# A change to a kernel

A Trainium2 kernel in Tile. Each change is traced through the code before it is run; then its result is given, and at the end why.

## The inputs

From the reference program:

~~~python
D_MODEL = 1024
BATCH = 1
SEQ = 512
DEPTH = 2
N_MIXERS = 3
N_SSD_LAYERS = (DEPTH + 2) // N_MIXERS
N_S5_LAYERS = (DEPTH + 1) // N_MIXERS
N_DSA_LAYERS = DEPTH // N_MIXERS
NORM_EPS = 1e-6
FFN_DIM = 2816
SSD_INNER = 2 * D_MODEL
SSD_HEAD_DIM = 64
SSD_HEADS = SSD_INNER // SSD_HEAD_DIM
SSD_GROUPS = 8
SSD_HEADS_PER_GROUP = SSD_HEADS // SSD_GROUPS
SSD_STATE = 128
SSD_CONV = 4
SSD_CONV_DIM = SSD_INNER + 2 * SSD_GROUPS * SSD_STATE
SSD_PROJ = SSD_INNER + SSD_CONV_DIM + SSD_HEADS
SCAN_CHUNK_MAX = 256
S5_GROUP_WIDTH = 16
S5_GROUPS = D_MODEL // S5_GROUP_WIDTH
S5_STATE = 64
ATTN_HEADS = 16
ATTN_HEAD_DIM = D_MODEL // ATTN_HEADS
IDX_HEADS = 8
IDX_DIM = 64
TOPK_MAX = 256
QUERY_BLOCK = 128
ROPE_THETA = 10000.0
DSA_Q = ATTN_HEADS * ATTN_HEAD_DIM
DSA_PROJ = DSA_SPLITS[-1] + IDX_HEADS
kernel_name = "hybrid_ssd_s5_dsa_macaron"
~~~

The reference program's inputs, by name, type and shape:

~~~text
x: float32 [1, 512, 1024]
ffn1_norm: float32 [2, 1024]
ffn1_w_in: float32 [2, 1024, 5632]
ffn1_w_out: float32 [2, 2816, 1024]
mix_norm: float32 [2, 1024]
ffn2_norm: float32 [2, 1024]
ffn2_w_in: float32 [2, 1024, 5632]
ffn2_w_out: float32 [2, 2816, 1024]
ssd_in_proj: float32 [1, 1024, 6176]
ssd_conv_w: float32 [1, 4, 4096]
ssd_conv_b: float32 [1, 4096]
ssd_dt_bias: float32 [1, 32]
ssd_a_log: float32 [1, 32]
ssd_d: float32 [1, 32]
ssd_gate_norm: float32 [1, 2048]
ssd_out_proj: float32 [1, 2048, 1024]
s5_b_re: float32 [1, 64, 64, 16]
s5_b_im: float32 [1, 64, 64, 16]
s5_c_re: float32 [1, 64, 16, 64]
s5_c_im: float32 [1, 64, 16, 64]
s5_lam_re: float32 [1, 64, 64]
s5_lam_im: float32 [1, 64, 64]
s5_log_step: float32 [1, 64]
s5_d: float32 [1, 1024]
s5_glu_w: float32 [1, 1024, 2048]
s5_glu_b: float32 [1, 2048]
dsa_in_proj: float32 [0, 1024, 1736]
dsa_out_proj: float32 [0, 1024, 1024]
final_norm: float32 [1024]
~~~

## The kernel

This version passes the check below. Parts that the changes do not touch are left out, as marked.

~~~python
import math
from contextlib import ExitStack
import concourse.bass as bass
import concourse.tile as tile
from concourse import mybir
from concourse.masks import make_identity
from concourse._compat import with_exitstack
F32 = mybir.dt.float32
F32R = mybir.dt.float32r
I32 = mybir.dt.int32
AF = mybir.ActivationFunctionType
OP = mybir.AluOpType
AX = mybir.AxisListType
T = 512
D = 1024
KD = 8
FF = 2816
FT = 22
PARTS = ((0, 8), (8, 15), (15, 22))
NG = 8
EPS = 1e-6
MAGIC = 12582912.0
MAN = {mybir.EngineType.PE}
STAGES = ["f1_0", "ssd", "f2_0", "f1_1", "s5", "f2_1"]
@with_exitstack
def trunk_kernel(ctx, tc, x, ffn1_norm, ffn1_w_in, ffn1_w_out, mix_norm, ffn2_norm, ffn2_w_in, ffn2_w_out,
# ... lines 27 to 30 left out
    V, S, G, PE = nc.vector, nc.scalar, nc.gpsimd, nc.tensor
    const = ctx.enter_context(tc.tile_pool(name="const", bufs=1))
    wpool = ctx.enter_context(tc.tile_pool(name="wpool", bufs=3))
    hpool = ctx.enter_context(tc.tile_pool(name="hpool", bufs=8))
    work = ctx.enter_context(tc.tile_pool(name="work", bufs=2))
    psum = ctx.enter_context(tc.tile_pool(name="psum", bufs=4, space=bass.MemoryType.PSUM))
    dram = ctx.enter_context(tc.tile_pool(name="dram", bufs=1, space=bass.MemoryType.DRAM))
    def mm_ps():
        return psum.tile([128, 512], F32, tag="mm", name="mm", bufs=4)
    def aux_ps():
        return psum.tile([128, 512], F32, tag="aux", name="aux", bufs=4)
    def paced(dst, src):
        tc.keep_in_program_order(nc.sync.dma_start(dst, src))
    def rows_ap(src, r0, n, w=128):
        return bass.AP(tensor=src.tensor, offset=src.offset + r0 * w, ap=[[w, n], [1, w]])
    ident = const.tile([128, 128], F32, name="ident")
    make_identity(nc, ident)
    ones = const.tile([128, 128], F32, name="ones")
    V.memset(ones, 1.0)
    kmask = const.tile([128, 16], F32, name="kmask")
    qres = const.tile([128, 8], F32, name="qres")
    qsel = const.tile([128, 128], F32, name="qsel")
    def masks():
        V.tensor_reduce(kmask, ident.rearrange("p (k q) -> p k q", q=8), axis=AX.X, op=OP.add)
        V.tensor_reduce(qres, ident.rearrange("p (k q) -> p q k", q=8), axis=AX.X, op=OP.add)
        V.tensor_copy(qsel.rearrange("p (c q) -> p c q", q=8), qres[:, None, :].to_broadcast([128, 16, 8]))
    xT = [const.tile([128, T], F32, name=f"xT{d}") for d in range(KD)]
    pre_es, xin_es = ExitStack(), ExitStack()
    pre = pre_es.enter_context(tc.tile_pool(name="pre0", bufs=2))
    xin = xin_es.enter_context(tc.tile_pool(name="xin", bufs=1))
    xt4 = xin.tile([128, 4, D], F32, name="xt4")
    def x_in(j, eng):
        js = slice(j * 256, j * 256 + 256)
        tc.keep_in_program_order(eng.dma_start(xt4[:, :, js], x[0].rearrange("(t p) d -> p t d", p=128)[:, :, js]))
    vrow = [xin.tile([n, 128], F32, name=f"vrow{i}") for i, n in enumerate((104, 128, 18, 16))]
    cols = [const.tile([128, v.shape[0]], F32, name=f"cols{i}") for i, v in enumerate(vrow)]
    C = {"f1": (3, 0), "cw": (1, 0), "sd": (2, 0), "dtb": (2, 16), "al": (2, 17)}
    def cols_of(i):
        n = vrow[i].shape[0]
        p = aux_ps()
        PE.transpose(p[:, :n], vrow[i], ident[0:n, 0:n])
        V.tensor_copy(cols[i], p[:, :n])
    tc.keep_in_program_order(nc.scalar.dma_start(vrow[3], rows_ap(ffn1_norm, 0, 16)))
    x_in(0, nc.sync)
    warm = const.tile([128, 1], F32, name="warm")
    r = 0
    for nm, src, n in (("mix", mix_norm, 16), ("f2", ffn2_norm, 16), ("fin", final_norm, 8),
                       ("gn", ssd_gate_norm, 16), ("cb", ssd_conv_b, 32), ("gb", s5_glu_b, 16)):
# ... lines 79 to 82 left out
    sdr = xin.tile([16, 2], F32, name="sdr")
    G.dma_start(sdr, rows_ap(ssd_d, 0, 16, 2))
    for i, src in enumerate((ssd_dt_bias, ssd_a_log)):
        G.dma_start(vrow[2][16 + i:17 + i].rearrange("a (q h) -> a q h", q=4),
                    bass.AP(tensor=src.tensor, offset=src.offset, ap=[[32, 1], [0, 4], [1, 32]]))
    def late_cols():
        V.tensor_copy(vrow[2][0:16].rearrange("a (h p) -> a h p", p=64), sdr[:, :, None].to_broadcast([16, 2, 64]))
        for i in range(3):
            cols_of(i)
    def col(nm, j=0, n=1):
        i, r0 = C[nm]
        return cols[i][:, r0 + j:r0 + j + n]
    def both(*fs):
        return lambda: [f() for f in fs]
    def newton_rsqrt(ps4, n, scale):
        v = work.tile([128, 16], F32, name="nw_v")[:, :n]
        hv = work.tile([128, 16], F32, name="nw_h")[:, :n]
        y = work.tile([128, 16], F32, name="nw_y")[:, :n]
        a = work.tile([128, 16], F32, name="nw_a")[:, :n]
        V.tensor_scalar(v, ps4, scale, EPS, op0=OP.mult, op1=OP.add)
        V.tensor_scalar(hv, v, -0.5, None, op0=OP.mult)
        V.tensor_scalar(a.bitcast(I32), v.bitcast(I32), 1, None, op0=OP.logical_shift_right)
        V.tensor_scalar(y.bitcast(I32), a.bitcast(I32), -1, 0x5f3759df, op0=OP.mult, op1=OP.add)
        for _ in range(3):
# ... lines 107 to 109 left out
        return y
    def compact_sum(accs, p=None, first=True, last=True):
        p = p or aux_ps()
        for i, acc in enumerate(accs):
            for c in range(4):
                for q in range(4):
                    PE.matmul(p[q * 32:(q + 1) * 32, c:c + 1], acc[:, c * 128 + q * 32:c * 128 + q * 32 + 32],
                              ones[:, 0:1], start=first and i == 0 and c == 0, stop=last and i == len(accs) - 1,
                              skip_group_check=True)
        return p
    def bcast_rows(y4):
        p = aux_ps()
        for c in range(4):
            PE.transpose(p[:, c * 128:(c + 1) * 128], y4[:, c:c + 1].to_broadcast([128, 128]), ident)
        return p
    class Prep:
        def __init__(self, kind, gain, sink=None):
            self.kind, self.gain, self.sink = kind, gain, sink
            self.H, self.L = [None] * KD, [None] * KD
            self.acc = None
            self.later = []
        def square(self, d):
            sq = work.tile([128, T], F32, name="sq")
            S.activation(sq, xT[d], AF.Square)
            if d == 0:
                self.acc = work.tile([128, T], F32, name="acc", bufs=1)
                V.tensor_copy(self.acc, sq)
            elif d < KD - 1:
                V.tensor_tensor(self.acc, self.acc, sq, op=OP.add)
            else:
                self.sq = sq
        def take(self, d):
            g = col(self.gain[0], self.gain[1] + d)
            if self.kind == "hilo":
                h = hpool.tile([128, T], F32R, name="hH")
                S.activation(h, xT[d], AF.Copy, scale=g)
                lo = hpool.tile([128, T], F32R, name="hL")
                V.scalar_tensor_tensor(lo, xT[d], g, h.bitcast(F32), op0=OP.mult, op1=OP.subtract)
                self.H[d], self.L[d] = h, lo
                self.square(d)
            else:
                self.square(d)
                self.later.append(self.sink(d, g))
        def sums(self):
            self.ps = compact_sum([self.acc, self.sq])
        def flush(self):
            while self.later:
                self.later.pop(0)()
        def finish(self):
            self.y4 = newton_rsqrt(self.ps[:, 0:4], 4, 1.0 / D)
            if self.kind == "hilo":
                self.rbc = work.tile([128, T], F32, name="rbc")
                S.copy(self.rbc, bcast_rows(self.y4))
    def fetch_w(src, kt, eng=None):
        st = wpool.tile([128, KD, 128], F32, name="wst", bufs=4)[:, :kt]
        i = (eng or nc.sync).dma_start(st, src.rearrange("(k p) c -> p k c", p=128))
        return st, i
    def load_w(src, kt, eng=None):
        return split_w(fetch_w(src, kt, eng)[0], kt)
    def split_w(st, kt):
        hi = wpool.tile([128, KD, 128], F32R, name="whi", bufs=3)[:, :kt]
        S.copy(hi, st)
        lo = wpool.tile([128, KD, 128], F32R, name="wlo", bufs=3)[:, :kt]
        V.tensor_tensor(lo, st, hi.bitcast(F32), op=OP.subtract)
        return hi, lo
    def proj(ps, w, H, L, first=True, last=True):
        hi, lo = w
        n = len(H)
        for k in range(n):
            PE.matmul(ps, hi[:, k], H[k], start=first and k == 0, stop=False)
            PE.matmul(ps, hi[:, k], L[k], start=False, stop=False)
            PE.matmul(ps, lo[:, k], H[k], start=False, stop=last and k == n - 1)
    def ffn(pr, w_in, w_out, nxt, fill=(), ready=(), done=(), pad=0):
        fill, ready, done = list(fill), list(ready), list(done)
        def pop():
            if fill:
                fill.pop(0)()
        with tc.tile_pool(name="ffn", bufs=2) as fp:
            if pad:
                fp.tile([128, pad // 4], F32, name="pad", bufs=1)
            for a, b in PARTS:
                AH, AL = [], []
                for f in range(a, b):
                    if done:
                        pg, pu = done.pop(0)
                    else:
                        pg, pu = mm_ps(), mm_ps()
                        wg = ready.pop(0) if ready else load_w(w_in[:, f * 128:(f + 1) * 128], KD)
                        proj(pg, wg, pr.H, pr.L)
                        if f == 0:
                            pr.sums()
                        wu = ready.pop(0) if ready else load_w(w_in[:, FF + f * 128:FF + (f + 1) * 128], KD)
                        proj(pu, wu, pr.H, pr.L)
                        if f == 0:
                            pr.finish()
                    gt = fp.tile([128, T], F32, name="gt")
                    V.tensor_tensor(gt, pg, pr.rbc, op=OP.mult)
                    S.activation(gt, gt, AF.Silu)
                    up = fp.tile([128, T], F32, name="up")
                    V.tensor_tensor(up, pu, pr.rbc, op=OP.mult)
                    V.tensor_tensor(up, up, gt, op=OP.mult)
                    ah = fp.tile([128, T], F32R, name="ah", bufs=8)
                    S.copy(ah, up)
                    al = fp.tile([128, T], F32R, name="al", bufs=8)
                    V.tensor_tensor(al, up, ah.bitcast(F32), op=OP.subtract)
                    AH.append(ah)
                    AL.append(al)
                    pop()
                for d in range(KD):
                    po = mm_ps()
                    proj(po, load_w(w_out[a * 128:b * 128, d * 128:(d + 1) * 128], b - a), AH, AL)
                    V.scalar_tensor_tensor(xT[d], po, 0.5, xT[d], op0=OP.mult, op1=OP.add)
                    if b == FT:
                        nxt.flush()
                        nxt.take(d)
                    pop()
            while fill:
                fill.pop(0)()
        nxt.flush()
        if nxt.kind != "hilo":
            nxt.sums()
            nxt.finish()
    def ssd(pr, nxt):
        w_in, w_out = ssd_in_proj[0], ssd_out_proj[0]
        with ExitStack() as es:
            sc = es.enter_context(tc.tile_pool(name="ssdc", bufs=1))
            sp = es.enter_context(tc.tile_pool(name="ssd", bufs=2))
            sp.tile([128, 24], F32, name="pad", bufs=1)
            def dec2():
                m = sp.tile([128, 2, T], F32, name="dec")
                return m[:, 0], m[:, 1]
            wd = wpool.tile([128, KD, 128], F32, name="wst", bufs=4)
            nc.sync.dma_start(wd[:, :, 0:32], w_in[:, 6144:6176].rearrange("(k p) c -> p k c", p=128))
            for q in range(1, 4):
                G.tensor_copy(wd[:, :, q * 32:(q + 1) * 32], wd[:, :, 0:32])
            pd = mm_ps()
            proj(pd, split_w(wd, KD), pr.H, pr.L)
            pr.sums()
            pf = mm_ps()
            proj(pf, load_w(w_in[:, 4096:4224], KD), pr.H, pr.L)
            pr.finish()
            v = sp.tile([128, T], F32, name="y")
            V.tensor_tensor(v, pd, pr.rbc, op=OP.mult)
            V.tensor_scalar(v, v, col("dtb"), None, op0=OP.add)
            ax, ex = dec2()
            V.scalar_tensor_tensor(ax, v, -1.0, v, op0=OP.mult, op1=OP.max)
            S.activation(ex, ax, AF.Exp, scale=-1.0)
            w1 = sp.tile([128, T], F32, name="cv")
            V.tensor_scalar(w1, ex, 1.0, None, op0=OP.add)
            ln = sp.tile([128, T], F32, name="y")
            S.activation(ln, w1, AF.Ln)
            rw, dt = dec2()
            S.activation(rw, ln, AF.Exp, scale=-1.0)
            V.scalar_tensor_tensor(w1, w1, -1.0, ex, op0=OP.add, op1=OP.subtract)
            V.tensor_tensor(w1, w1, rw, op=OP.mult)
            V.scalar_tensor_tensor(dt, v, 0.0, ln, op0=OP.max, op1=OP.add)
            V.tensor_tensor(dt, dt, w1, op=OP.subtract)
            acol = sc.tile([128, 1], F32, name="acol")
            S.activation(acol, col("al"), AF.Exp)
            V.tensor_scalar(acol, acol, -1.0, None, op0=OP.mult)
            dA = sp.tile([128, T], F32, name="y")
            V.tensor_scalar(dA, dt, acol, None, op0=OP.mult)
            rst = sp.tile([128, 4, 128], F32, tag="cb", name="rst", bufs=1)
            V.memset(rst, 1.0)
            V.memset(rst[:, :, 0:1], 0.0)
            cs = sp.tile([128, T], F32, name="y")
            V.tensor_tensor_scan(cs, rst.rearrange("p a b -> p (a b)"), dA, 0.0, op0=OP.mult, op1=OP.add)
            cse = sc.tile([128, 4], F32, name="cse")
            V.tensor_copy(cse, cs[:, 127::128])
            ew = sp.tile([128, T], F32, name="cv")
# ... lines 280 to 282 left out
            dce = sc.tile([128, 4], F32, name="dce")
# ... lines 284 to 288 left out
            tok = sc.tile([128, 4, 128], F32, name="tok")
            d_cs = dram.tile([32, T], F32, name="d_cs")
            nc.sync.dma_start(d_cs, cs[0:32])
            def cs_rows(dst, h, parts):
                n = dst.shape[-1]
                G.dma_start(dst, bass.AP(tensor=d_cs.tensor, offset=d_cs.offset + h * T + T - n,
                                         ap=[[0, parts]] + [[T, k] for k in dst.shape[1:-1]] + [[1, n]]))
            dd = sp.tile([32, 4, 32], F32, name="dd", bufs=1)
            V.tensor_tensor(dd, ident[0:32, None, 0:32].to_broadcast([32, 4, 32]),
                            dce[0:32, :, None].to_broadcast([32, 4, 32]), op=OP.mult)
            decS = sc.tile([128, 4, 32], F32, name="decS")
            def dt_tok():
                ptk = aux_ps()
                for c in range(4):
                    PE.transpose(ptk[:, c * 128:(c + 1) * 128], pack[:, c * 128:(c + 1) * 128], ident)
                V.tensor_copy(tok.rearrange("p a b -> p (a b)"), ptk)
                pds = aux_ps()
                PE.matmul(pds[:, :128], ones[0:32], dd.rearrange("p a b -> p (a b)"), start=True, stop=True)
                V.tensor_copy(decS.rearrange("p a b -> p (a b)"), pds[:, :128])
            def conv(ct):
# ... lines 309 to 316 left out
                cv = sp.tile([128, T], F32, name="cv")
# ... lines 318 to 322 left out
            def silu(cv, ct, nm):
                o = sp.tile([128, T], F32, name=nm)
                S.activation(o, cv, AF.Silu, bias=col("cb", ct))
                return o
            raws = [sc.tile([128, T + 4], F32, name=f"raw{i}") for i in range(2)]
            for raw in raws:
                V.memset(raw[:, 0:4], 0.0)
            YH, YL = [None] * 16, [None] * 16
            pend = []
            def pop():
                if pend:
                    pend.pop(0)()
            def out_rows(a, b, last=False):
                for d in range(KD):
                    po = mm_ps()
                    proj(po, load_w(w_out[a * 128:b * 128, d * 128:(d + 1) * 128], b - a), YH[a:b], YL[a:b])
                    V.tensor_tensor(xT[d], po, xT[d], op=OP.add)
                    if last:
                        nxt.take(d)
                    pop()
            def gate(ct, nm):
                p = mm_ps()
                proj(p, load_w(w_in[:, ct * 128:(ct + 1) * 128], KD), pr.H, pr.L)
                z = sp.tile([128, T], F32, name="cv")
                V.tensor_tensor(z, p, pr.rbc, op=OP.mult)
                sz = sp.tile([128, T], F32, name=nm)
                S.activation(sz, z, AF.Silu)
                return sz
            def scan(g, BT, CT, XS, SZ):
                st = {}
                def head():
# ... lines 354 to 357 left out
                    st["cb"] = sp.tile([128, T], F32, name="cb", bufs=1)
                    S.copy(st["cb"], pcb)
                    dtx = sp.tile([128, 4, 256], F32, name="dtx", bufs=1)
                    wx = sp.tile([128, 3, 256], F32, name="wx", bufs=1)
# ... lines 362 to 377 left out
                    btok = sp.tile([128, 384], F32, name="btok", bufs=1)
                    S.copy(btok, pbt[:, :384])
                    st["dtx"], st["wx"], st["bt"] = dtx, wx, btok
                def states():
                    SS = [None] * 4
# ... lines 383 to 386 left out
                    for c in range(3):
                        sn = sp.tile([128, 256], F32, name=f"st{c + 1}", bufs=1)
# ... lines 389 to 398 left out
                def rows(e):
                    h = 4 * g + 2 * e
                    m = sp.tile([128, 2, T], F32, name="dec")
                    cs_rows(m, h, 128)
                    ecs = sp.tile([128, T], F32, name="ecs")
                    for hh in range(2):
                        cs_rows(ecs[hh * 64:hh * 64 + 64, 128:], h + hh, 64)
                    G.affine_select(out=m.rearrange("p h (c t) -> p (h c) t", c=4),
                                    in_=m.rearrange("p h (c t) -> p (h c) t", c=4), compare_op=OP.is_ge, fill=-1e30,
                                    base=0, pattern=[[0, 8], [1, 128]], channel_multiplier=-1)
                    st["M", e], st["ecs", e] = m, ecs
                def exps(e):
                    m = st["M", e]
                    for hh in range(2):
                        h = 4 * g + 2 * e + hh
                        for c in range(4):
                            s = slice(c * 128, (c + 1) * 128)
                            tc.keep_in_program_order(
                                S.activation(m[:, hh, s], m[:, hh, s], AF.Exp, bias=tok[:, c, 32 + h:33 + h]))
                    ecs = st["ecs", e]
                    tc.keep_in_program_order(S.activation(ecs[:, 128:], ecs[:, 128:], AF.Exp))
                def decay(e):
                    m = st["M", e]
                    V.tensor_tensor(m, m, st["cb"][:, None, :].to_broadcast([128, 2, T]), op=OP.mult)
                def outp(e):
                    M = st["M", e]
# ... lines 425 to 437 left out
                    y = sp.tile([128, T], F32, name="y")
# ... lines 439 to 441 left out
                    sq = work.tile([128, T], F32, name="sq")
                    S.activation(sq, y, AF.Square)
                    st["y", e], st["sq", e] = y, sq
                def norm():
                    st["r"] = newton_rsqrt(compact_sum([st["sq", 0], st["sq", 1]])[:, 0:4], 4, 1.0 / 256)
                def final():
                    pb = bcast_rows(st["r"])
                    for e in range(2):
                        yn = st["y", e]
                        V.scalar_tensor_tensor(yn, yn, col("gn", 2 * g + e), pb, op0=OP.mult, op1=OP.mult)
                        yh = sp.tile([128, T], F32R, name="yh", bufs=8)
                        S.copy(yh, yn)
                        yl = sp.tile([128, T], F32R, name="yl", bufs=8)
                        V.tensor_tensor(yl, yn, yh.bitcast(F32), op=OP.subtract)
                        YH[2 * g + e], YL[2 * g + e] = yh, yl
                rows(0)
                def sums():
                    with tc.high_priority(4000):
                        norm()
# ... lines 461 to 465 left out
            for g in range(NG):
                BT = silu(conv(16 + g), 16 + g, "BT")
                pop()
                CT = silu(conv(24 + g), 24 + g, "CT")
                pop()
                XS, SZ = [], []
# ... lines 472 to 494 left out
    def s5_setup(pp, part):
        if part == 0:
            s5["H"] = dram.tile([128, 64, 128], F32, name="d_H")
            s5["P"] = dram.tile([128, 64, 256], F32, name="d_P")
            s5["t"] = [dram.tile([128, 2, 8, 64], F32, name=f"d_t{i}") for i in range(8)]
            s5["dT"] = const.tile([16, 64], F32, name="p_dT")
        d_H, d_P, d_t = s5["H"], s5["P"], s5["t"]
        st = {}
        def sm(nm, n=64):
            return pp.tile([128, n], F32, name="p_" + nm, bufs=1)
        def tt(o, a, b, op):
            V.tensor_tensor(o, a, b, op=op)
        def expf(o, src):
            a, n, r_, t = sm("ea"), sm("en"), sm("er"), sm("et")
            tc.keep_in_program_order(V.tensor_scalar(a, src, -87.0, 88.0, op0=OP.max, op1=OP.min))
# ... lines 510 to 523 left out
        def first_loads():
# ... lines 525 to 527 left out
            st["lrow"] = lrow = pp.tile([64, 2, 2, 64], F32, name="p_lrow", bufs=1)
# ... lines 529 to 531 left out
            st["drow"] = pp.tile([64, 16], F32, name="p_drow", bufs=1)
            G.dma_start(st["drow"], s5_d[0].rearrange("(g c) -> g c", c=16))
            sg = pp.tile([128, 2], F32, name="p_sg", bufs=1)
# ... lines 535 to 538 left out
        def load_b(i):
            if i == 0:
                st["B1"] = pp.tile([128, 64, 16], F32, name="p_B1", bufs=1)
            gs = slice(i * 8, i * 8 + 8)
            for h, src in enumerate((s5_b_re, s5_b_im)):
                paced(st["B1"][h * 64:h * 64 + 64, gs], src[0, gs].rearrange("g p c -> p g c"))
        def swap_b():
            st["B2"] = pp.tile([128, 64, 16], F32, name="p_B2", bufs=1)
            for h in range(2):
                paced(st["B2"][h * 64:h * 64 + 64], st["B1"][64 - h * 64:128 - h * 64])
        def load_c():
            st["crow"] = pp.tile([128, 8, 3, 64], F32, name="p_crow", bufs=1)
            for j, src in enumerate((s5_c_re, s5_c_im, s5_c_re)):
                paced(st["crow"][:, :, j], src[0].rearrange("(i a) c p -> (a c) i p", a=8))
        def rows():
            lrow = st["lrow"]
            p = aux_ps()
            for i in range(2):
                PE.transpose(p[:, i * 64:(i + 1) * 64], lrow[:, i].rearrange("g a b -> g (a b)"), ident[0:64, 0:64])
            PE.transpose(p[0:16, 128:192], st["drow"], ident[0:64, 0:64])
            st["lr"], st["li"] = sm("lr"), sm("li")
            V.tensor_copy(st["lr"], p[:, 0:64])
            V.tensor_copy(st["li"], p[:, 64:128])
            V.tensor_copy(s5["dT"], p[0:16, 128:192])
        def zeros():
            zz = pp.tile([16, 112], F32, name="p_zz", bufs=1)
            G.memset(zz, 0.0)
            ov = d_P.rearrange("(c q) g m -> q c g m", q=8)
            for q in range(1, 8):
                paced(ov[q, :, :, 128:128 + 16 * q], zz[:, None, 0:16 * q].to_broadcast([16, 64, 16 * q]))
        def c_cols(i):
            if i == 0:
                st["C"] = pp.tile([128, 2, 64, 16], F32, name="p_C", bufs=1)
            p = aux_ps()
            for k in range(2):
                for j in range(2):
                    tc.keep_in_program_order(PE.transpose(
                        p[:, j * 256 + k * 128:j * 256 + k * 128 + 128],
                        st["crow"][:, 2 * i + k, j:j + 2].rearrange("g a b -> g (a b)"), ident))
            S.copy(st["C"][:, :, 16 * i:16 * i + 16].rearrange("p a g c -> p a (g c)"),
                   p.rearrange("p (a n) -> p a n", a=2))
        def lam():
# ... lines 581 to 608 left out
            PR = pp.tile([128, 9, 64], F32, name="p_PR", bufs=1)
            PI = pp.tile([128, 9, 64], F32, name="p_PI", bufs=1)
# ... lines 611 to 614 left out
            tA = pp.tile([128, 8, 64], F32, name="p_tA", bufs=1)
            def cmul(oR, oI, aR, aI, bR, bI, t_):
                tt(oR, aR, bR, OP.mult)
                tt(t_, aI, bI, OP.mult)
                tt(oR, oR, t_, OP.subtract)
                tt(oI, aR, bI, OP.mult)
                tt(t_, aI, bR, OP.mult)
                tt(oI, oI, t_, OP.add)
# ... lines 623 to 644 left out
            ER = pp.tile([128, 8, 64], F32, tag="p_w", name="p_ER", bufs=5)
            EI = pp.tile([128, 8, 64], F32, tag="p_w", name="p_EI", bufs=5)
# ... lines 647 to 650 left out
            for nm, e in (("ER", ER), ("EI", EI)):
                st[nm] = pp.tile([128, 64, 8], F32, name="p_r" + nm, bufs=1)
# ... lines 653 to 657 left out
            s5["rho"] = const.tile([128, 64], F32, name="rho")
            V.tensor_copy(s5["rho"], ea)
            V.tensor_scalar(s, s, st["sg"][:, 0:1], None, op0=OP.mult)
            def usq(cc, ss):
                tt(t, cc, ss, OP.mult)
                tt(cc, cc, cc, OP.mult)
                tt(d1, ss, ss, OP.mult)
                tt(den, cc, d1, OP.add)
                tt(cc, cc, d1, OP.subtract)
                V.tensor_scalar(den, den, -1.0, 2.0, op0=OP.mult, op1=OP.add)
                tt(cc, cc, den, OP.mult)
                V.scalar_tensor_tensor(ss, t, 2.0, den, op0=OP.mult, op1=OP.mult)
            for _ in range(3):
                usq(c, s)
            UC = pp.tile([128, 6, 64], F32, name="p_UC", bufs=1)
            US = pp.tile([128, 2, 6, 64], F32, name="p_US", bufs=1)
# ... lines 674 to 684 left out
        def tables(i):
            gs = slice(i * 8, i * 8 + 8)
            cs = pp.tile([128, 2, 8, 64], F32, name="p_cs", bufs=2)
            tb = pp.tile([128, 2, 8, 32], F32, name="p_tb", bufs=1)
# ... lines 689 to 702 left out
        def ops(i):
            gs = slice(i * 4, i * 4 + 4)
            Ht = pp.tile([128, 4, 16, 8], F32, tag="p_w", name="p_Ht", bufs=5)
            t2 = pp.tile([128, 4, 9, 16], F32, tag="p_w", name="p_t2", bufs=5)
            def bm(a, m):
                return a[:, :, gs].rearrange("p m g -> p g m")[:, :, :, None].to_broadcast([128, 4, m, 16])
            def bc(a, m):
                return a[:, :, None, :].to_broadcast([128, 4, m, 16])
            def be(a):
                return a[:, gs][:, :, None, :].to_broadcast([128, 4, 16, 8])
            def bb(a):
                return a[:, :, :, None].to_broadcast([128, 4, 16, 8])
# ... lines 715 to 720 left out
            G9 = pp.tile([128, 4, 9, 16], F32, tag="p_w", name="p_G9", bufs=5)
# ... lines 722 to 725 left out
        def ops_pe(i):
# ... lines 727 to 732 left out
            hs = pp.tile([128, 4, 128], F32, tag="p_w", name="p_hs", bufs=5)
# ... lines 734 to 739 left out
            if i % 2 == 0:
                st["ks"] = pp.tile([16, 8, 128], F32, name="p_ks", bufs=1)
# ... lines 742 to 753 left out
        def save(names):
            for nm in names:
                s5[nm] = dram.tile(list(st[nm].shape), F32, name="d_" + nm)
                G.dma_start(s5[nm], st[nm])
        def restore(names):
            for nm in names:
                v = s5[nm]
                n = math.prod(v.shape[1:])
                t_ = pp.tile([128, n], F32, name="p_" + nm, bufs=1)
                if len(v.shape) == 4:
                    st[nm] = t_.rearrange("p (z a b) -> p z a b", z=v.shape[1], a=v.shape[2])
                else:
                    st[nm] = t_.rearrange("p (a b) -> p a b", a=v.shape[1])
                paced(st[nm], v)
# ... lines 768 to 780 left out
    def s5_sink(d, g):
        hp = s5["up"].tile([128, 8, 64], F32, name="s5u")
        S.activation(hp.rearrange("p q k -> p k q"), xT[d].rearrange("p (k q) -> p k q", q=8), AF.Copy, scale=g)
        if "u" not in s5:
            s5["u"] = [dram.tile([128, 8, 64], F32, name=f"d_u{i}") for i in range(KD)]
        nc.scalar.dma_start(s5["u"][d], hp)
        return lambda: None
# ... lines 788 to 790 left out
    def in_ops(i):
        if i not in s5_in:
            sp = s5["op"]
            U = sp.tile([128, 8, 64], F32, name="U", bufs=4)
            H = sp.tile([128, 8, 128], F32, name="opH", bufs=2)
            nc.sync.dma_start(H, s5["H"][:, gs8(i)])
            nc.sync.dma_start(U, s5["u"][i].rearrange("(g c) q k -> (c q) g k", c=16))
            tb = sp.tile([128, 2, 8, 64], F32, name="tb", bufs=3)
            nc.sync.dma_start(tb, s5["t"][i])
            s5_in[i] = U, H, tb
        return s5_in[i]
    def out_ops(i, h):
        if (i, h) not in s5_out:
            P_ = s5["op"].tile([128, 4, 256], F32, name="opP", bufs=5)
            nc.sync.dma_start(P_, s5["P"][:, i * 8 + h * 4:i * 8 + h * 4 + 4])
            s5_out[i, h] = P_
        return s5_out[i, h]
    NR = 2
    res = {}
    def glu_cols(j):
        c0 = (j % 2) * D + (j // 2) * 128
        return s5_glu_w[0, :, c0:c0 + 128]
    def res_w(j):
        st = wpool.tile([128, KD, 128], F32, name="wst", bufs=4)
        nc.sync.dma_start(st, glu_cols(j).rearrange("(k p) c -> p k c", p=128))
        hi = [hpool.tile([128, 4, 128], F32R, tag="hH", name="hH") for _ in range(2)]
        lo = [hpool.tile([128, 4, 128], F32R, tag="hL", name="hL") for _ in range(2)]
        for i in range(2):
            S.copy(hi[i], st[:, 4 * i:4 * i + 4])
            V.tensor_tensor(lo[i], st[:, 4 * i:4 * i + 4], hi[i].bitcast(F32), op=OP.subtract)
        res[j] = (hi, lo)
    def s5_stage(pr, nxt):
        with ExitStack() as es:
            sp = es.enter_context(tc.tile_pool(name="s5", bufs=2))
            rm = s5["op"].tile([128, 4, 16], F32, name="rm", bufs=1)
# ... lines 826 to 829 left out
            rL = s5["op"].tile([128, 64], F32, name="rL", bufs=1)
            V.tensor_copy(rL, p[:, 0:64])
            GH, GL = [None] * KD, [None] * KD
            def scan(i):
                U, W, tb = in_ops(i)
                V.tensor_tensor(U, U, rL[:, None, :].to_broadcast([128, 8, 64]), op=OP.mult)
                rh = sp.tile([128, 8, 64], F32, name="rh", bufs=1)
# ... lines 837 to 844 left out
                z1 = sp.tile([128, T], F32, name="z1", bufs=1)
                z2 = sp.tile([128, 8, 64], F32, name="z2")
# ... lines 847 to 851 left out
                z = sp.tile([128, 8, 64], F32, name="z", bufs=1)
                V.tensor_tensor_scan(fl(z), fl(rh), z1, 0.0, op0=OP.mult, op1=OP.add)
                v1 = sp.tile([128, 8, 64], F32, name="v1")
                v2 = sp.tile([128, 8, 64], F32, name="z2")
# ... lines 856 to 862 left out
            def mix(i, ins, gy):
                for h in range(2):
                    py = aux_ps()
                    for w, first in ((128, True), (0, False)):
                        for g in range(4):
                            for e in range(2):
                                PE.matmul(py[e * 64:e * 64 + 64, g * 128:g * 128 + 128], ins[e][0 if first else 1][:, h * 4 + g],
                                          out_ops(i + e, h)[:, g, w:w + 128], start=first and g == 0,
                                          stop=not first and g == 3, skip_group_check=True)
                    S.activation(gy[:, :, h * 4:h * 4 + 4].rearrange("p q g c -> p g q c"),
                                 py.rearrange("p (g q c) -> p g q c", g=4, q=8), AF.Gelu_apprx_tanh)
            def channels(i, gy):
                for e in range(2):
                    GH[i + e] = sp.tile([128, T], F32R, name="gh", bufs=8)
                    GL[i + e] = sp.tile([128, T], F32R, name="gl", bufs=8)
# ... lines 878 to 887 left out
            def glu_k(i):
                for j in range(2 * NR):
                    hi, lo = res[j]
                    proj(rps[j], (hi[i // 4][:, i % 4:i % 4 + 1], lo[i // 4][:, i % 4:i % 4 + 1]), GH[i:i + 1],
                         GL[i:i + 1], first=i == 0, last=i == KD - 1)
            def glu_out(d, pv, pg):
                sg = sp.tile([128, T], F32, tag="z2", name="sg")
                S.activation(sg, pg, AF.Sigmoid, bias=col("gb", 8 + d))
                V.scalar_tensor_tensor(sg, pv, col("gb", d), sg, op0=OP.add, op1=OP.mult)
                xv = xT[d].rearrange("p (k q) -> p q k", q=8)
                V.tensor_tensor(xv, xv, sg.rearrange("p (q k) -> p q k", q=8), op=OP.add)
                nxt.take(d)
            ins = {}
            for i in range(0, KD + 2, 2):
                if i < KD:
                    ins[i] = scan(i), scan(i + 1)
                if i:
                    gy = sp.tile([128, 8, 8, 16], F32, name="gy", bufs=1)
# ... lines 906 to 909 left out
                if i:
                    channels(i - 2, gy)
            p0, w0 = aux_ps(), load_w(glu_cols(2 * NR), KD, eng=G)
            n0 = KD - 2
            proj(p0, [w_[:, :n0] for w_ in w0], GH[:n0], GL[:n0], last=False)
            for i in (KD - 2, KD - 1):
                glu_k(i)
            proj(p0, [w_[:, n0:] for w_ in w0], GH[n0:], GL[n0:], first=False)
            for d in range(NR):
                glu_out(d, rps[2 * d], rps[2 * d + 1])
            for d in range(NR, KD):
                pp = []
                for j in (2 * d, 2 * d + 1):
                    if j == 2 * NR:
                        pp.append(p0)
                        continue
                    pp.append(aux_ps() if d in (2, 3) else mm_ps())
                    proj(pp[-1], load_w(glu_cols(j), KD, eng=G), GH, GL)
                glu_out(d, *pp)
    fin = {}
    def fin_sink(d, g):
        if "o" not in fin:
            fin["o"] = fin["p"].tile([128, 4, D], F32, name="fo", bufs=1)
        xg = fin["p"].tile([128, T], F32, name="xg")
        S.activation(xg, xT[d], AF.Copy, scale=g)
        def rows():
            p = aux_ps()
            for t in range(4):
                PE.transpose(p[:, t * 128:(t + 1) * 128], xg[:, t * 128:(t + 1) * 128], ident)
            V.tensor_copy(fin["o"][:, :, d * 128:(d + 1) * 128], p.rearrange("p (t c) -> p t c", t=4))
        return rows
    op_es, up_es = ExitStack(), ExitStack()
    def prep_for(st):
        if st is None:
            fin["p"] = ctx.enter_context(tc.tile_pool(name="fin", bufs=2))
            return Prep("final", ("fin", 0), fin_sink)
        if st == "ssd":
            return Prep("hilo", ("mix", 0))
        if st == "s5":
            s5["op"] = op_es.enter_context(tc.tile_pool(name="s5op", bufs=2))
            s5["up"] = up_es.enter_context(tc.tile_pool(name="s5u", bufs=2))
            return Prep("s5", ("mix", 8), s5_sink)
        L = int(st[-1])
        return Prep("hilo", (st[:2], 8 * L))
    stages = list(STAGES)
    stages.append(None)
    prep = prep_for(stages[0])
    pre0 = s5_setup(pre, 0)
    wq = []
    def first_w(j, eng):
        c0 = (j % 2) * FF + (j // 2) * 128
        st_, ins = fetch_w(ffn1_w_in[0][:, c0:c0 + 128], KD, eng)
        tc.keep_in_program_order(ins)
        wq.append(st_)
    first_w(0, nc.sync)
    x_in(1, nc.sync)
    first_w(1, nc.sync)
    x_in(2, nc.sync)
    x_in(3, nc.sync)
    first_w(2, nc.sync)
    first_w(3, nc.sync)
    done = [(mm_ps(), mm_ps()) for _ in range(2)]
    with tc.manual_schedule(engines={mybir.EngineType.Activation, mybir.EngineType.DVE, mybir.EngineType.PE}):
        xps, w = {}, {}
        def turn(d):
            xps[d] = aux_ps()
            for t in range(4):
                PE.transpose(xps[d][:, t * 128:(t + 1) * 128], xt4[:, t, d * 128:(d + 1) * 128], ident)
        def split_x(d):
            p, g = xps[d], col(prep.gain[0], prep.gain[1] + d)
            prep.H[d] = hpool.tile([128, T], F32R, name="hH")
            S.activation(prep.H[d], p, AF.Copy, scale=g)
            prep.L[d] = hpool.tile([128, T], F32R, name="hL")
            V.scalar_tensor_tensor(prep.L[d], p, g, prep.H[d].bitcast(F32), op0=OP.mult, op1=OP.subtract)
        def part(i, j, k, n=1):
            proj(done[i][j], [w_[:, k:k + n] for w_ in w[2 * i + j]], prep.H[k:k + n], prep.L[k:k + n], first=k == 0,
                 last=k + n == KD)
        S.activation(warm, ones[:, 0:1], AF.Copy, scale=ones[:, 0:1])
        cols_of(3)
        def keep_x(d):
            if d % 2:
                S.copy(xT[d], xps[d])
            else:
                V.tensor_copy(xT[d], xps[d])
        def ready_x(d):
            split_x(d)
            keep_x(d)
# ... lines 997 to 1036 left out
        before = [s for s in stages[:stages.index("s5")] if s[0] == "f"]
        s5_pre = before[-3:-1]
    for i, s in enumerate(stages[:-1]):
        pr, prep = prep, prep_for(stages[i + 1])
        nxt = prep
        if s == "ssd":
            with tc.manual_schedule(engines=MAN):
                ssd(pr, nxt)
        elif s == "s5":
            with tc.manual_schedule(engines=MAN):
                s5_stage(pr, nxt)
            op_es.close()
        else:
            L = int(s[-1])
            wi, wo = (ffn1_w_in, ffn1_w_out) if s[:2] == "f1" else (ffn2_w_in, ffn2_w_out)
            if s in s5_pre[:1]:
                ffn(pr, wi[L], wo[L], nxt, fill=pre0, ready=ready, done=done, pad=224)
                pre_es.close()
            elif s in s5_pre:
                with tc.tile_pool(name="pre1", bufs=2) as pp:
                    ffn(pr, wi[L], wo[L], nxt, fill=s5_setup(pp, 1))
            elif stages[i + 1] == "s5":
                fill = [lambda: None] * 46
                for j in range(2):
                    for h in range(2):
                        fill[24 + 4 * h + 2 * j] = lambda j=j, h=h: out_ops(j, h)
                for j in range(2):
                    fill[40 + 2 * j] = lambda j=j: in_ops(j)
                fill[44] = lambda: out_ops(2, 0)
                for j in range(2 * NR):
                    fill[39 + 2 * j] = lambda j=j: res_w(j)
                ffn(pr, wi[L], wo[L], nxt, fill=fill)
                up_es.close()
            else:
                ffn(pr, wi[L], wo[L], nxt)
    for t in range(4):
        if t % 2:
            V.tensor_scalar(fin["o"][:, t], fin["o"][:, t], prep.y4[:, t:t + 1], None, op0=OP.mult)
        else:
            S.activation(fin["o"][:, t], fin["o"][:, t], AF.Copy, scale=prep.y4[:, t:t + 1])
        (nc.sync, nc.scalar)[t % 2].dma_start(out[0, t * 128:(t + 1) * 128, :], fin["o"][:, t])
_INS = ["x", "ffn1_norm", "ffn1_w_in", "ffn1_w_out", "mix_norm", "ffn2_norm", "ffn2_w_in", "ffn2_w_out",
        "ssd_in_proj", "ssd_conv_w", "ssd_conv_b", "ssd_dt_bias", "ssd_a_log", "ssd_d", "ssd_gate_norm",
        "ssd_out_proj", "s5_b_re", "s5_b_im", "s5_c_re", "s5_c_im", "s5_lam_re", "s5_lam_im", "s5_log_step", "s5_d",
        "s5_glu_w", "s5_glu_b", "final_norm"]
_OUTS = [((1, 512, 1024), "float32")]
def kernel(**inputs):
    import numpy as _np
    import concourse.bacc as _bacc
    import concourse.tile as _tile
    from concourse import mybir as _mybir
    from concourse.bass_utils import run_bass_kernel_spmd as _run
    nc = _bacc.Bacc("TRN2", target_bir_lowering=False, num_devices=1)
    arrays, args = {}, []
    for name in _INS:
        a = _np.ascontiguousarray(inputs[name])
        arrays[f"in_{name}_dram"] = a
        args.append(nc.dram_tensor(f"in_{name}_dram", a.shape, _mybir.dt.from_np(a.dtype), kind="ExternalInput").ap())
    for i, (shape, dtype) in enumerate(_OUTS):
        dt = _mybir.dt.from_np(_np.dtype(dtype))
        args.append(nc.dram_tensor(f"out_{i}_dram", shape, dt, kind="ExternalOutput").ap())
    with _tile.TileContext(nc, schedule_with_timeline_sim=True) as tc:
        trunk_kernel(tc, *args)
    r = _run(nc, [arrays], core_ids=[0])
    return r.results[0]["out_0_dram"]
~~~

## The check

Each version is built for the chip and then run in the instruction-level simulator with its race detector on. The run must end, and the outputs must be finite and agree with the reference within bounds. A version can fail by a data race, a semaphore race, a deadlock, NaN or inf, wrong values, a read of memory that it has not written, or a refusal by the build. The simulator fills memory that was never written with NaN and refuses most reads of bytes that still belong to an earlier tile. Tile gives a tile its slot at its first write; tiles of one tag take their slots in the order in which the code first writes them, while other ready work may be reordered; a deadlock over slots is found when the kernel is built.

## Change 1, to the kernel above

~~~diff
--- before.py
+++ after.py
@@ -223,6 +223,190 @@
                         nxt.flush()
                         nxt.take(d)
                     pop()
+            while fill:
+                fill.pop(0)()
+        nxt.flush()
+        if nxt.kind != "hilo":
+            nxt.sums()
+            nxt.finish()
+    def accumulate(dst, src):
+        G.dma_start(dst, src, accum_op=OP.add)
+    def ffn7(pr, w_in, w_out, nxt, plain, fill=(), late=None):
+        fill = list(fill)
+        def pop():
+            if fill:
+                fill.pop(0)()
+        c0, c1 = slice(0, 256), slice(256, 512)
+        es = ExitStack()
+        with tc.tile_pool(name="ffn7", bufs=8) as fp:
+            sv = es.enter_context(tc.tile_pool(name="seven", bufs=2, side="right"))
+            TH, TL = [None] * 4, [None] * 4
+            def wsrc(j, k0, k1):
+                return w_in[k0 * 128:k1 * 128, j:j + 128].rearrange("(k p) c -> p k c", p=128)
+            def combine(k):
+                u, v = sv.tile([128, T], F32, name="gt"), sv.tile([128, T], F32, name="up")
+                S.activation(u, xT[k], AF.Copy, scale=col(pr.gain[0], pr.gain[1] + k))
+                S.activation(v, xT[k + 4], AF.Copy, scale=col(pr.gain[0], pr.gain[1] + k + 4))
+                t = sv.tile([128, 12, 128], F32, tag="wu", name="tf", bufs=3)[:, :8].rearrange("p (j c) q -> p j (c q)", j=4)
+                V.tensor_tensor(t[:, 1], u[:, c0], u[:, c1], op=OP.subtract)
+                V.tensor_tensor(t[:, 3], v[:, c1], u[:, c1], op=OP.subtract)
+                V.scalar_tensor_tensor(t[:, 2], t[:, 1], -1.0, v[:, c1], op0=OP.mult, op1=OP.subtract)
+                V.scalar_tensor_tensor(t[:, 0], t[:, 2], -1.0, v[:, c0], op0=OP.mult, op1=OP.subtract)
+                TH[k] = sv.tile([128, 4, 256], F32R, name="th", bufs=4)
+                S.copy(TH[k], t)
+                TL[k] = sv.tile([128, 4, 256], F32R, name="tl", bufs=4)
+                V.tensor_tensor(TL[k], t, TH[k].bitcast(F32), op=OP.subtract)
+            def four(st):
+                h = sv.tile([128, 4, 128], F32R, name="vh", bufs=4)
+                S.copy(h, st)
+                lo = sv.tile([128, 4, 128], F32R, name="vl", bufs=4)
+                V.tensor_tensor(lo, st, h.bitcast(F32), op=OP.subtract)
+                return h, lo
+            def raw(f):
+                g, _ = fetch_w(w_in[:, f * 128:(f + 1) * 128], KD)
+                u = sv.tile([128, 12, 128], F32, name="wu", bufs=3)
+                j = FF + f * 128
+                nc.sync.dma_start(u[:, 0:4], wsrc(j, 0, 4))
+                nc.sync.dma_start(u[:, 4:12], wsrc(j, 0, 8))
+                z = u[:, 0:4]
+                W = {}
+                accumulate(z, g[:, 0:4])
+                accumulate(u[:, 4:8], u[:, 8:12])
+                W[7] = four(z)
+                accumulate(z, u[:, 8:12])
+                W[6] = four(z)
+                accumulate(z, g[:, 4:8])
+                W[3] = four(z)
+                W["raw"] = g, u
+                return W
+            def split(W):
+                g, u = W["raw"]
+                h, lo = split_w(g, KD)
+                W[1], W[2] = (h[:, 0:4], lo[:, 0:4]), (h[:, 4:8], lo[:, 4:8])
+                h, lo = split_w(u[:, 4:12], KD)
+                W[5], W[4] = (h[:, 0:4], lo[:, 0:4]), (h[:, 4:8], lo[:, 4:8])
+            def mul(ps, w, mh, ml, first=False):
+                hi, lo = w
+                for k in range(4):
+                    PE.matmul(ps[:, c0], hi[:, k], mh[k], start=first and k == 0, stop=False, skip_group_check=True)
+                    PE.matmul(ps[:, c0], hi[:, k], ml[k], start=False, stop=False, skip_group_check=True)
+                    PE.matmul(ps[:, c0], lo[:, k], mh[k], start=False, stop=k == 3, skip_group_check=True)
+            def half(i, c):
+                return [h[:, c] for h in pr.H[4 * i:4 * i + 4]], [l[:, c] for l in pr.L[4 * i:4 * i + 4]]
+            def comb(j):
+                return [t[:, j] for t in TH], [t[:, j] for t in TL]
+            def gated(up, sign, gt, AH, AL):
+                V.scalar_tensor_tensor(up, up, sign, gt, op0=OP.mult, op1=OP.mult)
+                ah = fp.tile([128, T], F32R, name="ah")
+                S.copy(ah, up)
+                al = fp.tile([128, T], F32R, name="al")
+                V.tensor_tensor(al, up, ah.bitcast(F32), op=OP.subtract)
+                AH.append(ah)
+                AL.append(al)
+            class Pair:
+                def __init__(self, W, AH, AL):
+                    self.W, self.out = W, (AH, AL)
+                    self.gt, self.up = sv.tile([128, T], F32, name="gt"), sv.tile([128, T], F32, name="up")
+                def gate(self):
+                    self.A, self.B = mm_ps(), mm_ps()
+                    mul(self.A, self.W[1], *half(0, c0), first=True)
+                    S.copy(self.gt[:, c0], self.A[:, c0])
+                    mul(self.B, self.W[2], *half(1, c0), first=True)
+                    V.tensor_tensor(self.gt[:, c0], self.gt[:, c0], self.B[:, c0], op=OP.add)
+                    V.tensor_tensor(self.gt[:, c0], self.gt[:, c0], pr.rbc[:, c0], op=OP.mult)
+                def mid(self):
+                    self.E = aux_ps()
+                    mul(self.A, self.W[6], *comb(2))
+                    S.copy(self.up[:, c0], self.A[:, c0])
+                    mul(self.E, self.W[7], *comb(3), first=True)
+                def up2(self):
+                    mul(self.A, self.W[5], *comb(1))
+                    S.copy(self.up[:, c1], self.A[:, c0])
+                    V.tensor_tensor(self.up[:, c1], self.up[:, c1], self.E[:, c0], op=OP.add)
+                def gate2(self):
+                    mul(self.A, self.W[3], *half(1, c1))
+                    V.tensor_tensor(self.gt[:, c1], self.A[:, c0], pr.rbc[:, c1], op=OP.mult)
+                    S.activation(self.gt, self.gt, AF.Silu)
+                def up1(self):
+                    mul(self.E, self.W[4], *comb(0))
+                    V.tensor_tensor(self.up[:, c0], self.up[:, c0], self.E[:, c0], op=OP.add)
+                    V.tensor_tensor(self.gt, self.gt, pr.rbc, op=OP.mult)
+                    gated(self.up, -1.0, self.gt, *self.out)
+            W = None
+            for a, b in PARTS:
+                AH, AL = [], []
+                prev = None
+                for f in range(a, b):
+                    if f < plain:
+                        pg, pu = mm_ps(), mm_ps()
+                        proj(pg, load_w(w_in[:, f * 128:(f + 1) * 128], KD), pr.H, pr.L)
+                        if f == 0:
+                            pr.sums()
+                        proj(pu, load_w(w_in[:, FF + f * 128:FF + (f + 1) * 128], KD), pr.H, pr.L)
+                        if f == 0:
+                            pr.finish()
+                        if f == plain - 2:
+                            W = raw(plain)
+                        if f == plain - 1:
+                            split(W)
+                        gt, up = sv.tile([128, T], F32, name="gt"), sv.tile([128, T], F32, name="up")
+                        V.tensor_tensor(gt, pg, pr.rbc, op=OP.mult)
+                        S.activation(gt, gt, AF.Silu)
+                        V.tensor_tensor(up, pu, pr.rbc, op=OP.mult)
+                        gated(up, 1.0, gt, AH, AL)
+                        if f >= plain - 2:
+                            for k in ((0, 1) if f == plain - 2 else (2, 3)):
+                                combine(k)
+                        pop()
+                        continue
+                    p = Pair(W, AH, AL)
+                    if f + 1 < b:
+                        W = raw(f + 1)
+                    p.gate()
+                    if prev:
+                        prev.gate2()
+                    p.mid()
+                    if prev:
+                        prev.up1()
+                    if f + 1 < b:
+                        split(W)
+                    p.up2()
+                    prev = p
+                    pop()
+                n = b - a
+                pos, ws = [], []
+                def part(d, k0, k1):
+                    proj(pos[d], [w_[:, k0:k1] for w_ in ws[d]], AH[k0:k1], AL[k0:k1], first=k0 == 0, last=k1 == n)
+                for d in range(KD):
+                    ws.append(load_w(w_out[a * 128:b * 128, d * 128:(d + 1) * 128], n))
+                    pos.append(mm_ps())
+                    if d == 0:
+                        part(0, 0, n - 2)
+                        prev.gate2()
+                        prev.up1()
+                        if b == FT:
+                            es.close()
+                            if late:
+                                late()
+                        continue
+                    if d == 1:
+                        part(1, 0, n - 2)
+                        part(0, n - 2, n)
+                        part(1, n - 2, n)
+                        outs = (0, 1)
+                    else:
+                        if b < FT and d == 4:
+                            W = raw(b)
+                        part(d, 0, n)
+                        outs = (d,)
+                    for e in outs:
+                        V.scalar_tensor_tensor(xT[e], pos[e], 0.5, xT[e], op0=OP.mult, op1=OP.add)
+                        if b == FT:
+                            nxt.flush()
+                            nxt.take(e)
+                        pop()
+                if b < FT:
+                    split(W)
             while fill:
                 fill.pop(0)()
         nxt.flush()
@@ -941,7 +1125,6 @@
     op_es, up_es = ExitStack(), ExitStack()
     def prep_for(st):
         if st is None:
-            fin["p"] = ctx.enter_context(tc.tile_pool(name="fin", bufs=2))
             return Prep("final", ("fin", 0), fin_sink)
         if st == "ssd":
             return Prep("hilo", ("mix", 0))
@@ -1068,7 +1251,10 @@
                 ffn(pr, wi[L], wo[L], nxt, fill=fill)
                 up_es.close()
             else:
-                ffn(pr, wi[L], wo[L], nxt)
+                def late():
+                    fin["p"] = ctx.enter_context(tc.tile_pool(name="fin", bufs=2, side="right"))
+                with tc.manual_schedule(engines=MAN):
+                    ffn7(pr, wi[L], wo[L], nxt, 3, late=late)
     for t in range(4):
         if t % 2:
             V.tensor_scalar(fin["o"][:, t], fin["o"][:, t], prep.y4[:, t:t + 1], None, op0=OP.mult)
~~~

### Trace

1. Hunk by hunk.
 - Hunk 1 adds `accumulate` (a GpSimd DMA with add) and `ffn7`. Its pool `ffn7` has tags ah and al. Its right-side pool `seven` has tags gt, up, wu/tf, th, tl, vh, vl. It also uses wst, whi and wlo, plus PSUM tags mm and aux.
 - Hunk 2 removes the `fin` pool from `prep_for(None)`.
 - Hunk 3 runs the last `else` stage through `ffn7(..., 3, late=late)` with PE in manual order, and `late` opens `fin` on the right.

2. Which stages reach the new branch? `before` is f1_0, f2_0, f1_1, so `s5_pre` is f1_0, f2_0. f1_1 precedes s5. Only f2_1 is left, with pr gain ("f2", 8) and nxt kind "final".

3. Is the algebra right? Write gate halves G0, G1; up halves U0, U1; inputs X0, X1 with columns a, b.
 - Weights: z starts as U0. z+=g[0:4] gives W7=U0+G0. z+=u[8:12] gives W6=G0+U0+U1. z+=g[4:8] gives W3=G0+G1+U0+U1. u[4:8] becomes W5=U0+U1, and W4=U1.
 - Inputs: t1=X0a-X0b, t3=X1b-X0b, t2=X0b-X0a-X1b, t0=X1b-X0b+X0a-X1a.
 - gate a: A+B=G0X0a+G1X1a, correct.
 - gate b: G0X0a+W6t2+W5t1+W3X1b. The U terms are (U0+U1)(t2+t1+X1b)=0. The rest is G0(X0a+t2+X1b)+G1X1b=G0X0b+G1X1b, correct.
 - up a: G0X0a+W6t2+W7t3+W4t0. The G0 factor is X0a+t2+t3=0, U0 gets t2+t3=-X0a, U1 gets t2+t0=-X1a. That is minus up.
 - up b: U0 gets t2+t1+t3=-X0b, U1 gets t2+t1=-X1b, also minus. The sign -1.0 in `gated` repairs both.
 - rbc: gt takes it once before Silu and once after, for up. Correct.

4. Are PSUM reads taken at the right partial sums? A is read after W1, after W6, after W5 and after W3, each time before the next `mul` in PE order. E is read after W7 and again after W4. Only the first `mul` on A, B and E has start, so the written bits of columns 0:256 stay set and later products add. The Trainium skill allows a synchronised read in the middle of a group. Only c0 is read, and only c0 is written. Tile orders the engine reads against the PE writes of the same bank.

5. Do mm and aux slots suffice? At trip 4, A(3) lives until `prev.gate2()`, while A(4) and B(4) are written: 3 of 4. In the output phase A(7) and pos[0] are live, then pos[1]. E(3) and E(4) are 2 of 4 aux slots. No cycle.

6. Can vh (4 slots) deadlock? Raw(3) takes W7, W6, W3. Raw(4) in trip 3 takes one slot, then waits for `mid(3)`, which needs nothing of pair 4. Raw(5) needs W3(3), freed by `gate2(3)` after `gate(4)`. `gate(4)` needs only W1 and W2 of split(4), made from g(4), which no addition writes. The z additions of raw(4) wait only on `mid(3)`. Last trips 7, 14 and 21 create no raw. Closed.

7. Can whi/wlo (3 slots) deadlock? Split(4) in trip 3 follows `gate(3)`, so only the W5/W4 tile of pair 3 is held: 1+2=3. Split(5) in trip 4 follows `up1(3)`, again 3. At d=0 the load needs one slot while pair b-1 holds one; d=1 follows `up1`. The final split follows d=7. These fit.

8. wst and wu: g(b), fetched at d=4, is held until the split and leaves three wst slots for loads 5 to 7. wu starts with u(3), tf0, tf1; tf2 takes a freed slot, and u(3) itself is freed by split at f=2, emitted before combine(2). gt and up: pair 5's gt waits for `up1(3)` in trip 4, earlier in PE order.

9. Are the accumulating DMAs ordered and legal? Accumulation must be issued from GpSimd, which it is; all operands are fp32 in SBUF, so there is no cast. The skill warns that an accumulate beside another access to the same bytes loses data. Each z addition overlaps the prior one and the `four` reads, so Tile inserts waits. u[4:8] and z are disjoint bytes, both loaded before use.

10. Does `combine` see the right xT? It runs at f=1 and f=2, before the first xT update after part (0,8). TH and TL use four slots each, never reallocated. Shape: [128,8,128] becomes [128,4,256], matching.

11. Output parts: n=8, `part(0,0,6)` runs with seven AH entries present; up1 appends the eighth before `part(0,6,8)`. With n=7 the split is 0:5 and 5:7. pos[0] and pos[1] are separate banks. All eight d are reached once through outs (0,1),(2,)...(7,).

12. Is `fin["p"]` set in time? `late()` runs at b==FT, d==0, and the first `take` is after d==1. `es.close()` follows `up1`, the last use of `seven`. `fin` is right-side, so closing the left pool is not out of order there.

13. Space in bytes per partition, visible tiles.
 - const: 1536+96+16384+1088+32+512=19648.
 - wpool: 40960. hpool: 32768.
 - work: 512+4096+2048+4096=10752. Subtotal 104128.
 - seven: th 16384, tl 16384, vh 8192, vl 8192, wu 18432, gt 4096, up 4096 = 75776. ffn7: 32768.
 - Total 212672 against about 212,800, so only some 100 to 200 bytes remain. Hidden const tiles could consume that; the printed lines show none. After `es.close()`, fin needs only 16384+4096.

14. Operands: all matmul operands are F32R tiles written as F32R; moving width is 256. Each VectorE instruction has one PSUM input. PE manual order also covers `pr.sums`, `pr.finish` and the final `rows` transposes, each after its producers in program order.

15. Weighing: no value, slot or ordering fault was found. The riskiest new access is the repeated `accumulate(z, ...)` around `four(z)`, closed by overlap tracking on u[:,0:4]. The residual risk is the small space margin, a build refusal if hidden tiles are larger. The forecast is a pass.

Verdict before the run: it passes the check (chance of passing: 77 in 100).

### Result

The version passed the check.

## Why change 1 passed

A near version deadlocked:

~~~text
DeadlockException: Deadlock detected!
Tile whi_14981 (needed by I-14982, InstTensorCopy from kernel.py::171) is waiting for a slot of tag 'whi' (without tag= or offset=, a tile's tag is its name) of pool 'wpool' (bufs=3); all of that tag's slots are held by whi_14735, whi_14855, whi_14868.
Tile wst_15140 (needed by I-15141, InstDMACopy from kernel.py::165) is waiting for a slot of tag 'wst' (without tag= or offset=, a tile's tag is its name) of pool 'wpool' (bufs=4); all of that tag's slots are held by wst_14979, wst_15037, wst_15076, wst_15108.
[cut]
~~~

From that version to this one (the hunks that bear on the fault; one other is left out):

~~~diff
--- before.py
+++ after.py
@@ -273,14 +273,17 @@
                 accumulate(z, g[:, 0:4])
                 accumulate(u[:, 4:8], u[:, 8:12])
-                h, lo = split_w(g, KD)
-                W[1], W[2] = (h[:, 0:4], lo[:, 0:4]), (h[:, 4:8], lo[:, 4:8])
                 W[7] = four(z)
                 accumulate(z, u[:, 8:12])
                 W[6] = four(z)
+                accumulate(z, g[:, 4:8])
+                W[3] = four(z)
+                W["raw"] = g, u
+                return W
+            def split(W):
+                g, u = W["raw"]
+                h, lo = split_w(g, KD)
+                W[1], W[2] = (h[:, 0:4], lo[:, 0:4]), (h[:, 4:8], lo[:, 4:8])
                 h, lo = split_w(u[:, 4:12], KD)
                 W[5], W[4] = (h[:, 0:4], lo[:, 0:4]), (h[:, 4:8], lo[:, 4:8])
-                accumulate(z, g[:, 4:8])
-                W[3] = four(z)
-                return W
             def mul(ps, w, mh, ml, first=False):
                 hi, lo = w
@@ -343,6 +346,8 @@
                         if f == 0:
                             pr.finish()
+                        if f == plain - 2:
+                            W = raw(plain)
                         if f == plain - 1:
-                            W = weights(plain)
+                            split(W)
                         gt, up = sv.tile([128, T], F32, name="gt"), sv.tile([128, T], F32, name="up")
                         V.tensor_tensor(gt, pg, pr.rbc, op=OP.mult)
@@ -356,5 +361,6 @@
                         continue
                     p = Pair(W, AH, AL)
-                    W = weights(f + 1) if f + 1 < FT else None
+                    if f + 1 < b:
+                        W = raw(f + 1)
                     p.gate()
                     if prev:
@@ -363,10 +369,10 @@
                     if prev:
                         prev.up1()
+                    if f + 1 < b:
+                        split(W)
                     p.up2()
                     prev = p
                     pop()
                 n = b - a
-                if b == FT:
-                    pass
                 pos, ws = [], []
                 def part(d, k0, k1):
@@ -390,4 +396,6 @@
                         outs = (0, 1)
                     else:
+                        if b < FT and d == 4:
+                            W = raw(b)
                         part(d, 0, n)
                         outs = (d,)
@@ -398,4 +406,6 @@
                             nxt.take(e)
                         pop()
+                if b < FT:
+                    split(W)
             while fill:
                 fill.pop(0)()
~~~

The easiest place to break is tag `whi` (and `wlo`), with three slots under manual PE order. A tile's slot returns only after its last access, for these tiles a PE read, so each split here must have a slot that earlier PE work frees.

Inside a part, `split(W)` is written after `p.gate()` and `prev.up1()`. Only the current pair's W5/W4 tile is then held: 1 + 2 = 3.

At a part's end, `if f + 1 < b:` makes no next-pair weights. The last pair holds one slot, so `load_w` at d = 0 gets another. `part(0, 0, n - 2)` can run, and `prev.up1()` releases the pair's tile. The next part's `raw(b)` comes at d = 4, and its `split(W)` follows the whole output loop.

The near version called `weights(f + 1) if f + 1 < FT`, crossing the part boundary with its splits. Two slots went to the next part's pair and one stayed with the last pair's W5/W4. The d = 0 load needed a fourth, while the releasing `prev.up1()` stood behind the matmuls using that load. The message fits: whi_14981 waits on whi_14735, whi_14855 and whi_14868, and four `wst` tiles are stuck. Which tile is which is likely, since the message names no pair. The rule, from the code and message, is that a slot's release must not depend on its next tenant. Tile found this deadlock while building.

On a chip. No chip run of this version is shown, and a pass in the simulator leaves that open.

The trace in hindsight. Step 7 decided it, counting `whi` at 1 + 2 = 3 and at the d = 0 load; its counts recount correctly. Step 14 has false words. "all matmul operands are F32R tiles": `compact_sum`, reached by `pr.sums`, multiplies F32 `acc` by F32 `ones`. "moving width is 256": that holds for `mul`, while `proj` in the plain trips and output parts moves 512 columns. "Each VectorE instruction has one PSUM input": the right value is at most one; the subtractions in `combine` have none. None of these changes the outcome. The space sum of 212672 bytes recounts. The pass settles step 13's doubt that hidden tiles might overflow. Steps 9 and 12 rest partly on Tile's tracking and pool closing, which this pass bears out in the checker.

To carry over. When weight preparation is moved ahead under a manual PE order, count each shared tag's slots at every loop boundary, and check that the instruction releasing the needed slot does not come after work that needs the new tile.
